# A change to a kernel

A Trainium2 kernel in raw Bass. Each change is traced through the code before it is run; then its result is given, and at the end why.

## The inputs

From the reference program:

~~~python
D_MODEL = 1024
BATCH = 1
SEQ = 512
DEPTH = 2
DEC_BATCH = 8
DEC_SEQ = 8
PAST_LEN = 1024
PAGE_SIZE = 128
N_A_LAYERS = (DEPTH + 1) // 2
N_C_LAYERS = DEPTH // 2
MIX_WIDTH = D_MODEL
S5_WIDTH = MIX_WIDTH // 2
S5_GROUP = 16
S5_GROUPS = S5_WIDTH // S5_GROUP
S5_STATE = 64
S5_DT_MIN = 0.001
S5_DT_MAX = 0.1
MOBA_HEADS = 8
MOBA_HEAD_DIM = (MIX_WIDTH - S5_WIDTH) // MOBA_HEADS
MOBA_BLOCK = 256
MOBA_TOPK = 3
MOBA_QCHUNK = 16
ROPE_THETA = 500000.0
ROPE_DIM = MOBA_HEAD_DIM // 4
HGRN_WIDTH = MIX_WIDTH // 2
HGRN_HEADS = 4
HGRN_HEAD_DIM = HGRN_WIDTH // HGRN_HEADS
HGRN_CHUNK = 64
SB_HEADS = 8
SB_HEAD_DIM = (MIX_WIDTH - HGRN_WIDTH) // SB_HEADS
SB_QBLOCK = 128
IN_A = S5_WIDTH + 3 * MOBA_HEADS * MOBA_HEAD_DIM
IN_C = 4 * HGRN_WIDTH + 3 * SB_HEADS * SB_HEAD_DIM
D_FF = 2816
CONV_W = 3
PLE_DIM = 256
POOL_NUM = 5
POOL_DEN = 4
EPS = 1e-6
NEG = -1e30
kernel_name = 'hybrid_s5_moba_hgrn2_stickbreak_step'
~~~

The reference program's inputs, by name, type and shape:

~~~text
x_prompt: float32 [1, 512, 1024]
x_sample: float32 [8, 8, 1024]
p_prompt: float32 [2, 1, 512, 256]
p_sample: float32 [2, 8, 8, 256]
cache_moba_k: float32 [1, 80, 128, 8, 64]
cache_moba_v: float32 [1, 80, 128, 8, 64]
state_s5_re: float32 [1, 8, 32, 64]
state_s5_im: float32 [1, 8, 32, 64]
state_hgrn: float32 [1, 8, 4, 128, 128]
cache_sb_k: float32 [1, 80, 128, 8, 64]
cache_sb_v: float32 [1, 80, 128, 8, 64]
state_ffn: float32 [2, 8, 2, 5632]
page_table: int32 [8, 8]
g_mix_pre: float32 [2, 1024]
g_mix_post: float32 [2, 1024]
g_ffn_pre: float32 [2, 1024]
g_ffn_post: float32 [2, 1024]
w_ffn_up: float32 [2, 1024, 5632]
w_ffn_conv: float32 [2, 3, 5632]
b_ffn_conv: float32 [2, 5632]
w_ffn_down: float32 [2, 2816, 1024]
w_ple_proj: float32 [2, 256, 1024]
w_ple_gate: float32 [2, 1024, 1024]
g_ple: float32 [2, 1024]
w_in_a: float32 [1, 1024, 2048]
w_out_a: float32 [1, 1024, 1024]
s5_a_re: float32 [1, 32, 64]
s5_a_im: float32 [1, 32, 64]
s5_log_dt: float32 [1, 32]
s5_b_re: float32 [1, 32, 64, 16]
s5_b_im: float32 [1, 32, 64, 16]
s5_c_re: float32 [1, 32, 16, 64]
s5_c_im: float32 [1, 32, 16, 64]
s5_d: float32 [1, 32, 16]
s5_w_glu: float32 [1, 512, 512]
s5_b_glu: float32 [1, 512]
w_in_c: float32 [1, 1024, 3584]
w_out_c: float32 [1, 1024, 1024]
hgrn_lb: float32 [2, 512]
g_hgrn_norm: float32 [1, 128]
~~~

## The kernel

This version passes the check below. Parts that the changes do not touch are left out, as marked.

~~~python
from contextlib import ExitStack
import concourse.bass as bass
import numpy as np
from concourse import mybir
F32 = mybir.dt.float32
F32R = mybir.dt.float32r
I32 = mybir.dt.int32
ALU = mybir.AluOpType
ACT = mybir.ActivationFunctionType
AXX = mybir.AxisListType.X
P = 128
D = 1024
KD = D // P
TP = 512
NB = 8
TS = 8
NS = NB * TS
T = TP + NS
HALF = T // 2
DEPTH = 2
# ... lines 21 to 36 left out
HH = 4
CL = 128
NCL = TP // CL
LEVELS = [64, 32, 16, 8, 4, 2, 1]
EPS = 1e-6
NEG = -1e30
ATT_SCALE = HD ** -0.5
# ... lines 44 to 49 left out
VEC = {}
# ... lines 51 to 54 left out
    VEC[_name] = _at
    _at += _n
NVEC = _at
CON = {"ident": 0, "ones": P, "rot": 2 * P, "tri": 3 * P}
NCON = 4 * P + NB
LCON = [{"cos": 0, "sin": T, "causal": 2 * T, "new": 2 * T + P},
        {"reset": 0, "level": T, "causal": T + 7 * 64, "new": T + 7 * 64 + P}]
NLCON = 2 * T + P + NB // 2 * NS
def build(nc, A):
    with ExitStack() as ctx:
        def sb(name, cols, dt=F32, parts=P):
            return ctx.enter_context(nc.sbuf_tensor("sb_" + name, [parts, cols], dt))
        def sem(name):
            return ctx.enter_context(nc.semaphore(name))
# ... lines 69 to 80 left out
        y_sb = sb2("y_sb", KD * T)
        con = sb("con", NCON)
        lcon = sb("lcon", NLCON)
        vec = sb("vec", DEPTH * NVEC)
# ... lines 85 to 88 left out
        psum = ctx.enter_context(nc.psum_tensor("psum", [P, 8, 512], F32))
# ... lines 90 to 104 left out
        ident, ones, rot, tri = (con[:, CON[x]:CON[x] + P] for x in ("ident", "ones", "rot", "tri"))
        eps_col = small[:, 0:1]
# ... lines 107 to 113 left out
        def vcol(layer, name, k=0):
            c = layer * NVEC + VEC[name] + k
            return vec[:, c:c + 1]
        pe_stage, act_stage, dve_stage = sem("pe_stage"), sem("act_stage"), sem("dve_stage")
# ... lines 118 to 125 left out
        dve_step, act_step = sem("dve_step"), sem("act_step")
        sq_ready, rs_ready = sem("sq_ready"), sem("rs_ready")
        part_sq, part_sum, prod_ready, late_norm = sem("part_sq"), sem("part_sum"), sem("prod_ready"), sem("late_norm")
        stored = sem("stored")
# ... lines 130 to 132 left out
            def do(self, ins):
                self.n += 1
                ins.then_inc(self.s, 1)
                self.eng.wait_ge(self.s, self.base + self.n)
# ... lines 137 to 264 left out
        def act_split_rhs(e, src, high, after=None):
# ... lines 266 to 287 left out
        def mm_split(e, out, w, x, kb, first=True, last=True, x_parts=None):
            for k in range(kb):
                if x_parts is not None:
                    e.eng.wait_ge(xl_ready, x_parts + k + 1)
                for half in range(2):
                    cols = slice(half * HALF, (half + 1) * HALF)
# ... lines 294 to 336 left out
        def act_rstd(e, t, cols, ready=None):
# ... lines 338 to 384 left out
        def dve_update(e, layer, gain, half, arrive=None, rs=True):
# ... lines 386 to 406 left out
        def act_split_half(e, src, high, half, after=None):
# ... lines 408 to 417 left out
        def mm_half(e, out, w, x, half, x_parts=None, ks=range(KD)):
# ... lines 419 to 626 left out
        def act_rope(e, acc):
            for m in range(9):
                if m < 8:
                    t = acc.next("act")
                    wait_filled(e, t)
                    e.eng.activation(halves(zqk[:, m, :]), pair(t.s), ACT.Copy).then_inc(copied["act"], 1)
# ... lines 633 to 659 left out
        kp_full, mt_zero = sem("kp_full"), sem("mt_zero")
        tables_ready, hin_ready, roped = sem("tables_ready"), sem("hin_ready"), sem("roped")
        mt_in = [sem("mt_in0"), sem("mt_in1")]
# ... lines 663 to 698 left out
        def act_s5_states(e, acc):
            for ri in range(2):
                for j in range(2):
                    t = acc.next("act")
                    wait_filled(e, t)
                    e.eng.activation(xw[ri][:, 8 * j:8 * j + 8, :].rearrange("p (b g) n -> p b (g n)", b=2),
                                     psum[:, 2 * t.s:2 * t.s + 2, :], ACT.Copy).then_inc(copied["act"], 1)
            for ri in range(2):
                for j in range(2):
                    t = acc.next("act")
                    wait_filled(e, t)
                    e.eng.activation(halves(hin[ri][:, 8 * j:8 * j + 8, :].rearrange("p g c -> p (g c)")), pair(t.s),
                                     ACT.Copy).then_inc(copied["act"], 1)
            for j in range(4):
# ... lines 713 to 717 left out
                e.eng.activation(kp[j % 2].rearrange("p (i g) n -> p g i n", g=2),
                                 psum[0:SC, 2 * t.s:2 * t.s + 2, :].rearrange("p g (i n) -> p g i n", i=4),
                                 ACT.Copy).then_inc(copied["act"], 1)
# ... lines 721 to 777 left out
        def sp_s5_kernels(ld):
            ld.sp.wait_ge(mt_zero, 1)
            for j in range(4):
                ld.sp.wait_ge(kp_full, j + 1)
# ... lines 782 to 824 left out
        def act_s5_out(e, acc):
            for what, j, t in s5_out_tiles(acc):
# ... lines 827 to 832 left out
                else:
                    e.eng.activation(y[:, j, :].rearrange("p (c b s) -> p b s c", b=2, s=4),
                                     pair(t.s).rearrange("p b (s c) -> p b s c", s=4),
                                     ACT.Copy).then_inc(copied["act"], 1)
# ... lines 837 to 843 left out
        def act_glu(e, acc):
            for m in range(4):
                t = acc.next("act")
                wait_filled(e, t)
                e.eng.activation(halves(sgate[:, m, :]), pair(t.s), ACT.Sigmoid, bias=vcol(0, "b_glu", m))\
# ... lines 849 to 880 left out
        def between(pieces, u, last, due):
            apart, units = due
            for x in range(u, 8 * NPAIR + 16) if u == last else [u]:
                for i, p in enumerate(pieces):
                    for d in units:
                        if apart * i + d == x:
                            next(p, None)
        kv_in = [sem(f"kv_in{i}") for i in range(4)]
        queries, k_used, v_used, z_copied, bias_ready, sw_ready, wt_full, wt_ready, rden_ready, o_scaled, ot_full, y_copied = (
# ... lines 890 to 903 stand in the diff
                            src = cache[bass.ds(ids[s][g], 1)]
                            src = src.rearrange("a p n -> p (a n)") if len(cache.shape) == 3 else \
                                src.rearrange("a p c n -> p (a c n)")
                            eng.dma_start(kv[at + s][:, g, :], src).then_inc(kv_in[at + s], 16)
            pair_of(0, NB * layer - 1 if layer else None)
            with eng.Fori(1, NPAIR) as i:
                pair_of(i, NB * layer - 1 + 2 * i)
        def pe_sample_pair(e, layer, i):
            pe = e.eng
            n = NPAIR * layer + i
            if i == 0:
                pe.wait_ge(queries, layer + 1)
            for s in range(2):
                pe.wait_ge(kv_in[s], 16 * NPG * (n + 1))
                keys = kv[s].rearrange("p g (c n) -> p g c n", c=4)
                for half in range(2):
                    for c in range(4):
                        last = pe.matmul(psum[32 * c:32 * c + 32, 5 + half, :], qz[:, c, i, s, :],
                                         keys[:, 4 * half:4 * half + 4, c, :], start=(s == 0), stop=(s == 1))
# ... lines 923 to 932 left out
            for g in range(NPG):
                pe.transpose(psum[:, 5 + g // 4, (g % 4) * P:(g % 4 + 1) * P], wz[:, g * P:(g + 1) * P], ident)
            pe.transpose(s_newt, wz[:, PAST:KEYS], ident).then_inc(wt_full, 1)
# ... lines 936 to 953 left out
        def act_turned(e, n):
# ... lines 955 to 959 left out
            act.activation(wt[0:NS, NPG, :], s_newt, ACT.Copy).then_inc(wt_ready, 1)
# ... lines 961 to 990 left out
        sco_ready, nmx_ready, prob_ready, pn_ready, ptr_ready, pt_ready, o_unit, o_copied = (
            sem(x) for x in ("sco_ready", "nmx_ready", "prob_ready", "pn_ready", "ptr_ready", "pt_ready", "o_unit", "o_copied"))
# ... lines 993 to 1026 left out
        def act_moba_prompt(e):
            act = e.eng
            def copy_out(c):
                act.wait_ge(o_unit, 8 * (c + 1))
                act.activation(y[:, 4 + c, 0:TP], psum[:, 4, :], ACT.Copy).then_inc(o_copied, 1)
            act.wait_ge(stored, 16 * 5)
            act.preload_act_table_set("natural_log_exp_and_others")
            samples = [act_moba_sample(e, i) for i in range(NPAIR)]
            for u in range(len(UNITS) + 1):
                if u < len(UNITS):
# ... lines 1037 to 1041 left out
                    act.activation(pb[u % 2][:, 0:n], psum[:, u % 2, 0:n], ACT.Exp, scale=ATT_SCALE,
                                   bias=stat[:, 2 + u % 2:3 + u % 2], accum_out=stat[:, 4 + u % 2:5 + u % 2])\
                       .then_inc(prob_ready, 1)
                if u >= 1:
# ... lines 1046 to 1049 left out
                    act.activation(ptb[(u - 1) % 2][:, 0:i + 1, :], psum[:, 2 + (u - 1) % 2, 0:P * (i + 1)]
                                   .rearrange("p (j n) -> p j n", j=i + 1), ACT.Copy).then_inc(pt_ready, 1)
# ... lines 1052 to 1056 left out
        def dve_moba_prompt(e):
            v, do = e.eng, e.st.do
            v.wait_ge(stored, 16 * 5)
# ... lines 1060 to 1093 left out
        def dve_moba_sample(e, i):
            v, do, w, m = e.eng, e.st.do, wz, sst
            tt = v.tensor_tensor
            sums, eq, late, pen, mx, nmx, bias, den = (m[:, 0:4], m[:, 4:8], m[:, 8:12], m[:, 12:16], m[:, 30:36],
# ... lines 1098 to 1101 left out
            new = lcon[:, LCON[0]["new"] + NS * i:LCON[0]["new"] + NS * (i + 1)]
            do(v.scalar_tensor_tensor(w[:, PAST:KEYS], s_new, ATT_SCALE, new, ALU.mult, ALU.add))
            blocks = psum[:, 5:7, :].rearrange("p b n -> p (b n)").rearrange("p (j x) -> p j x", j=4)
# ... lines 1105 to 1117 left out
            v.tensor_scalar(bias, pen, nmx, None, ALU.add).then_inc(bias_ready, 1)
# ... lines 1119 to 1134 left out
        fst_in, pt_in, pw_in = sem("fst_in"), sem("pt_in"), sem("pw_in")
        conv_a, conv_d, geg_ready, x_new = sem("conv_a"), sem("conv_d"), sem("geg_ready"), sem("x_new")
# ... lines 1137 to 1152 left out
        def sp_dense(ld, slot0, slabs_n, at, per=1):
# ... lines 1154 to 1309 left out
        def sp_up(ld, n0):
            sp = ld.sp
# ... lines 1312 to 1586 left out
        def sp_layer_end(ld, at, up_stage, pre):
# ... lines 1588 to 1594 left out
            for s in (pe_stage, act_stage, dve_stage):
                ld.sp.wait_ge(s, up_stage)
            plew_row = ld.row + KD
            for j in range(2):
                ld.sp.dma_start(plew[:, j], A["w8"][plew_row + j].rearrange("p (k n) -> p k n", k=KD)).then_inc(pw_in, 16)
# ... lines 1600 to 1612 left out
        def heads(at, n=T):
            return cut(at, HH * n).rearrange("p (h t) -> p h t", h=HH)
        qh, kh, bh, gh = (heads(take(HH * T)) for _ in range(4))
        vh = cut(take(4 * 512), 4 * 512).rearrange("p (i n) -> p i n", i=4)
        vhs = cut(take(512), 512)
        s0_at = take(NB * HH * P)
        s0 = cut(s0_at, NB * HH * P).rearrange("p (b h v) -> p b h v", b=NB, h=HH)
        sp_state = cut(take(HH * P), HH * P).rearrange("p (h v) -> p h v", h=HH)
        att_at = take(HH * NCL * P)
        att = cut(att_at, HH * NCL * P).rearrange("p (u t) -> p u t", t=CL)
        att_s = cut(take(HH * NS), HH * NS).rearrange("p (h t) -> p h t", h=HH)
        assert _c[0] <= 26300, _c[0]
        ex = a_sb[:, 0:HH * T].rearrange("p (h t) -> p h t", h=HH)
        qe = a_sb[:, HH * T:HH * T + HH * HALF].rearrange("p (h t) -> p h t", h=HH)
        kt = a_sb[:, HH * T:HH * T + 2048].rearrange("p (u d) -> p u d", d=P)
        kt_s = rstd[0:NS, 0:HH * P].rearrange("p (h d) -> p h d", h=HH)
        ke = y_sb[:, 0:HH * T].rearrange("p (h t) -> p h t", h=HH)
        lv_tmp = y_sb[:, HH * T:HH * T + 1024]
        lv_tmp_s = y_sb[0:NS, HH * T + 1024:HH * T + 1024 + HH * 32]
        vx = y_sb[0:NS, 0:HH * NB * P].rearrange("p (h b v) -> p h b v", h=HH, b=NB)
# ... lines 1633 to 1643 left out
        def pe_proj_c(e, acc):
            t = rows_tiles(acc)
            e.eng.wait_ge(x_new, 2 * KD * e.pre + KD)
            for g in range(2):
# ... lines 1648 to 1652 left out
                else:
                    wait_emptied(e, t["p"])
                    pe_squares(e, psum[:, 2 * t["p"].s, 0:HALF], 1, range(KD)).then_inc(acc_ready, 1)
# ... lines 1656 to 1690 left out
        def dve_proj_c(e, acc):
# ... lines 1692 to 1697 left out
            a0, a1 = (vec[:, NVEC + VEC[x]:NVEC + VEC[x] + 4] for x in ("lb0", "lb1"))
            do(tt(m, a0, a1, ALU.max))
            do(tt(e0, a0, m, ALU.subtract))
            do(tt(e1, a1, m, ALU.subtract))
# ... lines 1702 to 1708 left out
            do(tt(lb, lb, e0, ALU.subtract))
# ... lines 1710 to 1720 left out
            for m in range(20):
# ... lines 1722 to 1728 left out
                do(v.tensor_scalar(bh[:, i, :], kh[:, i, :], oml[:, i:i + 1], lb[:, i:i + 1], ALU.mult, ALU.add))
                do(v.tensor_scalar(kh[:, i, :], bh[:, i, :], -1.0, 1.0, ALU.mult, ALU.add))
        def sp_proj_c(ld, n):
            for j in range(4):
                ld.load(j, n + 9)
            for j in range(4):
                ld.load(4 + j, n + 12)
            sp_split_first(ld)
            sp_dense_split(ld, 20, n + 32)
        lf_ready, b_ready, dg_ready, ex_ready, exa_ready, qk_ready, lv_ready, kk_ready, kt_ready, ktc_ready = (
            sem(x) for x in ("lf_ready", "b_ready", "dg_ready", "ex_ready", "exa_ready", "qk_ready", "lv_ready", "kk_ready",
# ... lines 1740 to 1746 stand in the diff
                hh, c = divmod(u, NCL)
                pe.matmul(psum[:, u // 4, (u % 4) * P:(u % 4 + 1) * P], kh[:, hh, c * CL:(c + 1) * CL],
                          qh[:, hh, c * CL:(c + 1) * CL], start=True, stop=True)
            for hh in range(HH):
                last = pe.matmul(psum[0:NS, 4, hh * NS:(hh + 1) * NS], kh[:, hh, TP:T], qh[:, hh, TP:T],
# ... lines 1752 to 1934 stand in the diff
        DUE_C = {"pe": (8, (4, 7, 11, 12, 13, 14)), "act": (8, (8, 9, 10, 11)), "dve": (8, (8, 10, 13, 14))}
        zs_ready, zc_ready, nz_ready, l_ready, sp_ready, tt_ready, d_ready, w_ready, ow_ready, ocp_ready = (
            sem(x) for x in ("zs_ready", "zc_ready", "nz_ready", "l_ready", "sp_ready", "tt_ready", "d_ready", "w_ready",
                             "ow_ready", "ocp_ready"))
        SBU = [(hh, j) for hh in range(NH) for j in (3, 2, 1, 0)]
        def pe_sb_prompt(e):
            pe = e.eng
            samples = [pe_sample_pair(e, 1, i) for i in range(NPAIR)]
            for u in range(len(SBU) + 2):
# ... lines 1944 to 1950 left out
                if 1 <= u <= len(SBU):
# ... lines 1952 to 1958 left out
                    if j < 3:
                        pe.matmul(psum[:, 2 + b, P:n], tri, s_t[b][:, P:n], start=True, stop=False)
                        last = pe.matmul(psum[:, 2 + b, P:n], ones, r_t[b][:, P:n], start=False, stop=True)
                    last.then_inc(tt_ready, 1)
                if u >= 2:
# ... lines 1964 to 1968 left out
                    pe.matmul(psum[r0:r0 + 64, 4, j * P:TP], vt[:, j, hh * HD:(hh + 1) * HD], w_t[u % 2][:, 0:n],
                              start=(j == 3), stop=True, skip_group_check=True).then_inc(ow_ready, 1)
                between(samples, u, len(SBU) + 1, DUE_C["pe"])
        def act_sb_prompt(e):
            act = e.eng
            act.preload_act_table_set("natural_log_exp_and_others")
            def copy_out(c):
                act.wait_ge(ow_ready, 8 * (c + 1))
                act.activation(y[:, 4 + c, 0:TP], psum[:, 4, :], ACT.Copy).then_inc(ocp_ready, 1)
            samples = [act_sb_sample(e, i) for i in range(NPAIR)]
            for u in range(len(SBU) + 2):
                if 1 <= u <= len(SBU):
# ... lines 1981 to 1983 left out
                    act.activation(e_t[b][:, 0:n], e_t[b][:, 0:n], ACT.Ln, bias=one_col).then_inc(l_ready, 1)
                if u >= 2:
# ... lines 1986 to 1989 left out
                    act.activation(w_t[b][:, 0:n], w_t[b][:, 0:n], ACT.Exp).then_inc(w_ready, 1)
                if u < len(SBU):
# ... lines 1992 to 1995 left out
                    act.activation(z_t[b][:, 0:n], psum[:, b, 0:n], ACT.Copy, scale=ATT_SCALE).then_inc(zc_ready, 1)
# ... lines 1997 to 1999 left out
        def dve_sb_prompt(e):
# ... lines 2001 to 2005 left out
            for u in range(len(SBU) + 2):
                if u >= 2:
# ... lines 2008 to 2011 left out
                    tt(w_t[b][:, 0:n], z_t[b][:, 0:n], psum[:, 2 + b, 0:n], ALU.subtract).then_inc(d_ready, 1)
# ... lines 2013 to 2035 left out
        def act_sb_sample(e, i):
            act, z, x = e.eng, wz, we
            act.wait_ge(k_used, NB + 2 * i + 2)
            act.activation(z[:, 0:PAST].rearrange("p (a n) -> p a n", a=2), psum[:, 5:7, :], ACT.Copy,
                           scale=ATT_SCALE).then_inc(z_copied, 1)
# ... lines 2041 to 2043 left out
            act.activation(x, x, ACT.Ln, bias=one_col).then_inc(soft_ready, 1)
            yield
            act.wait_ge(sub_ready, i + 1)
            act.activation(z, z, ACT.Exp).then_inc(sw_ready, 1)
# ... lines 2048 to 2050 left out
        def dve_sb_sample(e, i):
# ... lines 2052 to 2055 left out
            new = lcon[:, LCON[1]["new"] + NS * i:LCON[1]["new"] + NS * (i + 1)]
            do(stt(z[:, PAST:KEYS], s_new, ATT_SCALE, new, ALU.mult, ALU.add))
# ... lines 2058 to 2062 left out
            do(v.tensor_tensor_scan(out=x[:, ::-1], data0=one_col.to_broadcast([P, KEYS]), data1=x[:, ::-1], initial=0.0,
                                    op0=ALU.mult, op1=ALU.add))
            tt(z, z, x, ALU.subtract).then_inc(sub_ready, 1)
            yield
            yield from dve_outputs(e, i, NPAIR + i, None)
        y_stored = sem("y_stored")
        @block.sync
        def _(sp):
            sp.dma_start(con[:, :], A["con"]).then_inc(con_in, 16)
            sp.dma_start(small[:, :], A["small"]).then_inc(con_in, 16)
            for k in range(KD):
                sp.dma_start(h[:, k], A["x"].rearrange("(k p) t -> p k t", p=P)[:, k]).then_inc(x_in[k], 16)
            sp.dma_start(vec[:, :], A["vec"]).then_inc(vec_in, 16)
            sp.dma_start(pages[0:1, :], A["pages"]).then_inc(pages_in, 16)
            sp.dma_start(lcon[:, :], A["lcon"][0]).then_inc(lcon_in, 16)
            for dst, name in S5_LOADS:
                sp.dma_start(dst, A[name]).then_inc(s5_in, 16)
            ld = Loader(sp)
            sp_proj_a(ld, 1)
            at = 1 + 29 + 12 + 8
            ld.load(0, at + 2)
            ld.load(1, at + 4)
            at += 4
            def after_keys():
                sp_split_first(ld)
                for s in (pe_stage, act_stage, dve_stage):
# ... lines 2089 to 2095 stand in the diff
            for s in (pe_stage, act_stage, dve_stage):
                sp.wait_ge(s, 3)
            sp.dma_start(lcon[:, :], A["lcon"][1]).then_inc(lcon_in, 16)
# ... lines 2099 to 2108 stand in the diff
                    sp.wait_ge(h_new, (10 + half) * KD + k + 1)
                    sp.dma_start(A["o_h"].rearrange("(k p) t -> p k t", p=P)[:, k, COLS[half]], h[:, k, COLS[half]])\
                        .then_inc(y_stored, 16)
            sp.wait_ge(y_stored, 16 * 2 * KD)
        @block.gpsimd
        def _(eng):
            def ended(stage):
                for s in (pe_stage, act_stage, dve_stage):
                    eng.wait_ge(s, stage)
            def store(dst, src):
                eng.dma_start(dst, src).then_inc(stored, 16)
# ... lines 2120 to 2127 left out
            ended(3)
            eng.dma_start(fst, A["ffn_st"][0]).then_inc(fst_in, 16)
            ended(4)
            store(A["o_ffn"][0], fo)
            ended(4)
            eng.dma_start(ptile, A["p"][0].rearrange("(k p) t -> p k t", p=P)).then_inc(pt_in, 16)
            ended(5)
            eng.wait_ge(stored, 16 * 6)
            eng.dma_start(s0, A["hgrn_st"]).then_inc(hg_in, 16)
# ... lines 2137 to 2144 stand in the diff
            eng.dma_start(fst, A["ffn_st"][1]).then_inc(fst_in, 16)
            ended(8)
            store(A["o_ffn"][1], fo)
            ended(8)
            eng.dma_start(ptile, A["p"][1].rearrange("(k p) t -> p k t", p=P)).then_inc(pt_in, 16)
            eng.wait_ge(stored, eng_stores[0])
        @block.scalar
        def _(eng):
            e, acc = Engine(eng, act_stage, act_step), Acc()
# ... lines 2154 to 2166 left out
            eng.wait_ge(stored, 16 * 6)
# ... lines 2168 to 2171 left out
            eng.wait_ge(stored, 16 * 11)
# ... lines 2173 to 2177 left out
        def _(eng):
            e, acc = Engine(eng, dve_stage, dve_step), Acc()
# ... lines 2180 to 2200 left out
            eng.wait_ge(stored, 16 * 6)
# ... lines 2202 to 2206 left out
            eng.wait_ge(stored, 16 * 11)
# ... lines 2208 to 2239 left out
def shape_constants():
    con = np.zeros((P, NCON), np.float32)
# ... lines 2242 to 2250 left out
    lcon = np.zeros((2, P, NLCON), np.float32)
# ... lines 2252 to 2260 left out
    kb, kt = np.divmod(np.arange(NS), TS)
    qs, qt = r // 16 % 2, r % TS
    same = kb[None, None, :] == 2 * np.arange(NB // 2)[None, :, None] + qs[:, None, None]
    def new(ok):
# ... lines 2265 to 2283 left out
def lay_out(x):
    A = {}
# ... lines 2286 to 2288 left out
    vec = np.zeros((P, DEPTH * NVEC), np.float32)
# ... lines 2290 to 2340 left out
def kernel(**inputs):
# ... lines 2342 to 2345 left out
    A = {n: nc.dram_tensor(n, v.shape, mybir.dt.from_np(v.dtype), kind="ExternalInput").ap() for n, v in arrays.items()}
    for n, shape in OUTS.items():
        A[n] = nc.dram_tensor(n, shape, F32, kind="ExternalOutput").ap()
    build(nc, A)
    r = run_bass_kernel_spmd(nc, [arrays], core_ids=[0]).results[0]
    def keys(v, n):
# ... lines 2352 to 2368 left out
~~~

## The check

Each version is built for the chip and then run in the instruction-level simulator with its race detector on. The run must end, and the outputs must be finite and agree with the reference within bounds. A version can fail by a data race, a semaphore race, a deadlock, NaN or inf, wrong values, a read of memory that it has not written, or a refusal by the build. The simulator fills memory that was never written with NaN and refuses most reads of bytes that still belong to an earlier tile. The race detector takes semaphore waits and drains, with what follows from them, as order. Queue order serves between TensorE's matmuls and transposes, except in the row-tile case below; on another engine it does not order a compute instruction's write after an earlier compute instruction's read, whatever the distance. It also counts as data races, when nothing orders them, two engines on one PSUM bank and 32-partition quadrant, reads included; two matmuls from different row tiles of one tiling mode into one bank and quadrant; and two Pool instructions in which different Q7 cores both read or both write the same 16 partitions, the cores being counted from each operand's start partition. A wait on an engine's compute instruction covers its earlier compute instructions. Most reads of SBUF or PSUM bytes last written under another tensor's name are refused, padding included.

## Change 1, to the kernel above

~~~diff
--- before.py
+++ after.py
@@ -890,14 +890,14 @@
             sem(x) for x in ("queries", "k_used", "v_used", "z_copied", "bias_ready", "sw_ready", "wt_full", "wt_ready",
                              "rden_ready", "o_scaled", "ot_full", "y_copied"))
         neg_ready, soft_ready, sub_ready = sem("neg_ready"), sem("soft_ready"), sem("sub_ready")
-        def sp_stream(eng, keys, values, layer, after_keys=None):
+        def sp_stream(eng, keys, values, layer, gate_at, gate):
             def pair_of(i, n):
                 ids = [[eng.value_load(pages[0:1, bass.ds((2 * i + s) * NPG + g, 1)], min_val=0,
                                        max_val=keys.shape[0] - 1) for g in range(NPG)] for s in range(2)]
                 for cache, at, used in ((keys, 0, k_used), (values, 2, v_used)):
-                    if at == 2 and n is None:
-                        after_keys()
                     for s in range(2):
+                        if at + s == gate_at and isinstance(i, int):
+                            gate()
                         if n is not None:
                             eng.wait_ge(used, n + s)
                         for g in range(NPG):
@@ -1740,7 +1740,12 @@
                              "kt_ready", "ktc_ready"))
         st_mm, st_new, vx_ready, sk_mm, sk_new, os_ready, oc_ready, osq_ready, ors_ready = (
             sem(x) for x in ("st_mm", "st_new", "vx_ready", "sk_mm", "sk_new", "os_ready", "oc_ready", "osq_ready", "ors_ready"))
-        hg_in = sem("hg_in")
+        hg_in, exb_ready, qx_ready = sem("hg_in"), sem("exb_ready"), sem("qx_ready")
+        GROUPS = (slice(0, 2), slice(2, 4))
+        def level_bank(i, g):
+            return (5 if i % 2 == 0 else 0) + g
+        def sample_bank(i, g):
+            return ((7, 4) if i % 2 == 0 else (2, 3))[g]
         def pe_hgrn(e):
             pe = e.eng
             for u in range(16):
@@ -1752,183 +1757,213 @@
                                  start=True, stop=True)
             last.then_inc(dg_ready, 1)
             for i, w in enumerate(LEVELS):
-                pe.wait_ge(qk_ready, i + 1)
-                b0 = 5 if i % 2 == 0 else 0
-                for u in range(16):
+                for g in range(2):
+                    pe.wait_ge(qk_ready, 2 * i + g + 1)
+                    for u in range(8):
+                        hh, c = 2 * g + u // NCL, u % NCL
+                        last = pe.matmul(psum[:, level_bank(i, g), u * 64:(u + 1) * 64], ke[:, hh, c * CL:(c + 1) * CL],
+                                         qe[:, hh, c * 64:(c + 1) * 64], start=True, stop=True)
+                    if w <= TS // 2:
+                        for hh in (2 * g, 2 * g + 1):
+                            last = pe.matmul(psum[0:NS, sample_bank(i, g), hh * 32:(hh + 1) * 32], ke[:, hh, TP:T],
+                                             qe[:, hh, 256:288], start=True, stop=True)
+                    last.then_inc(lv_ready, 1)
+            for g in range(2):
+                pe.wait_ge(kk_ready, g + 1)
+                for u in range(8 * g, 8 * g + 8):
                     hh, c = divmod(u, NCL)
-                    last = pe.matmul(psum[:, b0 + u // 8, (u % 8) * 64:(u % 8 + 1) * 64], ke[:, hh, c * CL:(c + 1) * CL],
-                                     qe[:, hh, c * 64:(c + 1) * 64], start=True, stop=True)
-                if w <= TS // 2:
-                    for hh in range(HH):
-                        last = pe.matmul(psum[0:NS, b0 + 2, hh * 32:(hh + 1) * 32], ke[:, hh, TP:T],
-                                         qe[:, hh, 256:288], start=True, stop=True)
-                last.then_inc(lv_ready, 1)
-            pe.wait_ge(kk_ready, 1)
-            for u in range(16):
-                hh, c = divmod(u, NCL)
-                pe.transpose(psum[:, u // 4, (u % 4) * P:(u % 4 + 1) * P], ke[:, hh, c * CL:(c + 1) * CL], ident)
-            for hh in range(HH):
-                last = pe.transpose(psum[0:NS, 4, hh * P:(hh + 1) * P], ke[:, hh, TP:T], ident)
-            last.then_inc(kt_ready, 1)
-            pe.wait_ge(ktc_ready, 1)
-            for c in range(NCL):
+                    pe.transpose(psum[:, u // 4, (u % 4) * P:(u % 4 + 1) * P], ke[:, hh, c * CL:(c + 1) * CL], ident)
+                for hh in (2 * g, 2 * g + 1):
+                    last = pe.transpose(psum[0:NS, 4, hh * P:(hh + 1) * P], ke[:, hh, TP:T], ident)
+                last.then_inc(kt_ready, 1)
+            def states(c):
                 for hh in range(HH):
                     last = pe.matmul(psum[:, 5 + c % 2, hh * P:(hh + 1) * P], kt[:, NCL * hh + c, :],
                                      vh[:, c, hh * P:(hh + 1) * P], start=True, stop=True)
                 last.then_inc(st_mm, 1)
+            def out_of(hh, c):
+                return psum[:, hh, c * CL:(c + 1) * CL]
+            pe.wait_ge(ktc_ready, 2)
+            states(0)
+            for hh in range(HH):
+                for c in range(NCL):
+                    pe.matmul(out_of(hh, c), vh[:, c, hh * P:(hh + 1) * P], att[:, NCL * hh + c, :], start=(c == 0),
+                              stop=(c == 0), skip_group_check=True)
+            pe.wait_ge(ktc_ready, 3)
+            for hh in range(HH):
+                pe.matmul(psum[:, 4, hh * NS:(hh + 1) * NS], vhs[0:NS, hh * P:(hh + 1) * P], att_s[0:NS, hh, :],
+                          start=(hh == 0), stop=False, skip_group_check=True)
+            pe.wait_ge(hg_in, 16)
+            pe.wait_ge(qx_ready, 1)
+            for c in range(NCL):
+                if c + 1 < NCL:
+                    if c:
+                        pe.wait_ge(st_new, c)
+                    states(c + 1)
                 if c:
                     pe.wait_ge(st_new, c)
-                for hh in range(HH):
-                    o = psum[:, hh, c * CL:(c + 1) * CL]
-                    last = pe.matmul(o, vh[:, c, hh * P:(hh + 1) * P], att[:, NCL * hh + c, :], start=True, stop=(c == 0))
-                    if c:
-                        last = pe.matmul(o, sp_state[:, hh, :], qh[:, hh, c * CL:(c + 1) * CL], start=False, stop=True)
-                last.then_inc(os_ready, 1)
-            pe.wait_ge(hg_in, 16)
-            for hh in range(HH):
+                    for hh in range(HH):
+                        last = pe.matmul(out_of(hh, c), sp_state[:, hh, :], qh[:, hh, c * CL:(c + 1) * CL], start=False,
+                                         stop=True, skip_group_check=True)
+                    last.then_inc(os_ready, 1)
                 for b in range(NB):
-                    o = psum[:, 4, hh * NS + b * TS:hh * NS + (b + 1) * TS]
-                    pe.matmul(o, vhs[0:NS, hh * P:(hh + 1) * P], att_s[0:NS, hh, b * TS:(b + 1) * TS],
-                              start=True, stop=False)
-                    last = pe.matmul(o, s0[:, b, hh, :], qh[:, hh, TP + b * TS:TP + (b + 1) * TS],
-                                     start=False, stop=True)
+                    last = pe.matmul(psum[:, 4, c * NS + b * TS:c * NS + (b + 1) * TS], s0[:, b, c, :],
+                                     qh[:, c, TP + b * TS:TP + (b + 1) * TS], start=False, stop=True, skip_group_check=True)
             last.then_inc(os_ready, 1)
+            def sample_state(hh):
+                for g in range(2):
+                    last = pe.matmul(psum[:, (5, 6, 7, 4)[2 * (hh % 2) + g], :], kt_s[:, hh, :], vx[:, hh, 4 * g:4 * g + 4, :],
+                                     start=True, stop=True)
+                last.then_inc(sk_mm, 1)
+            def norm_sums(g):
+                pe.wait_ge(osq_ready, g + 1)
+                for i, hh in enumerate((2 * g, 2 * g + 1)):
+                    for half in range(2):
+                        last = pe.matmul(psum[:, 2 * i + half, 0:HALF], ones, bh[:, hh, half * HALF:(half + 1) * HALF],
+                                         start=True, stop=True)
+                last.then_inc(ors_ready, 1)
             pe.wait_ge(vx_ready, 1)
             pe.wait_ge(st_new, NCL)
-            for hh in range(HH):
-                b0 = 5 if hh % 2 == 0 else 0
-                if hh == 1:
-                    pe.wait_ge(oc_ready, 1)
-                if hh >= 2:
-                    pe.wait_ge(sk_new, hh - 1)
-                for g in range(2):
-                    last = pe.matmul(psum[:, b0 + g, :], kt_s[:, hh, :],
-                                     vx[:, hh, 4 * g:4 * g + 4, :], start=True, stop=True)
-                last.then_inc(sk_mm, 1)
-            pe.wait_ge(osq_ready, 1)
-            pe.wait_ge(sk_new, HH)
-            for hh in range(HH):
-                for half in range(2):
-                    last = pe.matmul(psum[:, 2 * hh + half, 0:HALF], ones, bh[:, hh, half * HALF:(half + 1) * HALF],
-                                     start=True, stop=True)
-            last.then_inc(ors_ready, 1)
+            sample_state(0)
+            pe.wait_ge(oc_ready, 2)
+            sample_state(1)
+            norm_sums(0)
+            pe.wait_ge(sk_new, 1)
+            sample_state(2)
+            pe.wait_ge(sk_new, 2)
+            sample_state(3)
+            pe.wait_ge(exa_ready, 2 * len(LEVELS) + 3)
+            norm_sums(1)
         def act_hgrn(e):
             act = e.eng
             act.preload_act_table_set("natural_log_exp_and_others")
-            act.activation(bh, bh, ACT.Ln).then_inc(lf_ready, 1)
+            for g in GROUPS:
+                act.activation(bh[:, g, :], bh[:, g, :], ACT.Ln).then_inc(lf_ready, 1)
             for i, w in enumerate(LEVELS):
-                act.wait_ge(ex_ready, i + 1)
-                x = ex if w <= TS // 2 else ex[:, :, 0:TP]
-                act.activation(x, x, ACT.Exp).then_inc(exa_ready, 1)
-            act.wait_ge(qk_ready, len(LEVELS))
-            act.activation(ex, bh, ACT.Exp)
-            act.wait_ge(ex_ready, len(LEVELS) + 1)
-            act.activation(ke, ke, ACT.Exp).then_inc(exa_ready, 1)
-            act.wait_ge(kt_ready, 1)
-            act.activation(kt.rearrange("p (b u) d -> p b (u d)", b=4), psum[:, 0:4, :], ACT.Copy)
+                for n, g in enumerate(GROUPS):
+                    act.wait_ge(ex_ready, 2 * i + n + 1)
+                    x = ex[:, g, :] if w <= TS // 2 else ex[:, g, 0:TP]
+                    act.activation(x, x, ACT.Exp).then_inc(exa_ready, 1)
+            for n, g in enumerate(GROUPS):
+                act.wait_ge(ex_ready, 2 * len(LEVELS) + n + 1)
+                act.activation(ke[:, g, :], ke[:, g, :], ACT.Exp).then_inc(exa_ready, 1)
+            act.activation(ex, bh, ACT.Exp).then_inc(exb_ready, 1)
+            for n in range(2):
+                act.wait_ge(kt_ready, n + 1)
+                act.activation(kt[:, 8 * n:8 * n + 8, :].rearrange("p (b u) d -> p b (u d)", b=2), psum[:, 2 * n:2 * n + 2, :],
+                               ACT.Copy).then_inc(ktc_ready, 1)
             act.activation(kt_s, psum[0:NS, 4, :].rearrange("p (h d) -> p h d", h=HH), ACT.Copy).then_inc(ktc_ready, 1)
-            act.wait_ge(os_ready, NCL + 1)
-            act.activation(kh[:, :, 0:TP], psum[:, 0:4, :], ACT.Copy)
-            act.activation(kh[:, :, TP:T], psum[:, 4, 0:HH * NS].rearrange("p (h t) -> p h t", h=HH), ACT.Copy)\
-               .then_inc(oc_ready, 1)
-            act.wait_ge(oc_ready, 1)
-            act.activation(bh, kh, ACT.Square).then_inc(osq_ready, 1)
-            act.wait_ge(ors_ready, 1)
-            e.st.do(act.activation(ex.rearrange("p h (a n) -> p (h a) n", a=2), psum[:, :, 0:HALF], ACT.Ln,
-                                   scale=1.0 / P, bias=eps_col))
-            act.activation(ex, ex, ACT.Exp, scale=-0.5).then_inc(exa_ready, 1)
+            act.wait_ge(os_ready, NCL)
+            for g in GROUPS:
+                act.activation(kh[:, g, 0:TP], psum[:, g, :], ACT.Copy)
+                act.activation(kh[:, g, TP:T], psum[:, 4, g.start * NS:g.stop * NS].rearrange("p (h t) -> p h t", h=2),
+                               ACT.Copy).then_inc(oc_ready, 1)
+            for n, g in enumerate(GROUPS):
+                act.wait_ge(oc_ready, n + 1)
+                act.activation(bh[:, g, :], kh[:, g, :], ACT.Square).then_inc(osq_ready, 1)
+            for n, g in enumerate(GROUPS):
+                act.wait_ge(ors_ready, n + 1)
+                act.wait_ge(sk_new, 2 * n + 2)
+                e.st.do(act.activation(ex[:, g, :].rearrange("p h (a n) -> p (h a) n", a=2), psum[:, 0:4, 0:HALF], ACT.Ln,
+                                       scale=1.0 / P, bias=eps_col))
+                act.activation(ex[:, g, :], ex[:, g, :], ACT.Exp, scale=-0.5).then_inc(exa_ready, 1)
         def dve_hgrn(e):
             v, do = e.eng, e.st.do
             tt = v.tensor_tensor
             L = LCON[1]
             do(v.memset(ke, 0.0))
-            v.wait_ge(lf_ready, 1)
             for hh in range(HH):
+                v.wait_ge(lf_ready, hh // 2 + 1)
                 do(v.tensor_tensor_scan(out=bh[:, hh, :], data0=lcon[:, L["reset"]:L["reset"] + T], data1=bh[:, hh, :],
                                         initial=0.0, op0=ALU.mult, op1=ALU.add))
-            def add_diagonal():
+            def add_diagonal(g):
                 v.wait_ge(dg_ready, 1)
-                do(tt(att, psum[:, 0:4, :].rearrange("p b n -> p (b n)").rearrange("p (u t) -> p u t", t=CL),
-                      ident.unsqueeze(1).to_broadcast([P, 16, CL]), ALU.mult))
-                do(tt(att_s[0:NS], psum[0:NS, 4, 0:HH * NS].rearrange("p (h t) -> p h t", h=HH),
-                      ident[0:NS, 0:NS].unsqueeze(1).to_broadcast([NS, HH, NS]), ALU.mult))
-            def add_level(i):
+                do(tt(att[:, 8 * g:8 * g + 8, :], psum[:, 2 * g:2 * g + 2, :].rearrange("p b (u t) -> p (b u) t", t=CL),
+                      ident.unsqueeze(1).to_broadcast([P, 8, CL]), ALU.mult))
+                do(tt(att_s[0:NS, GROUPS[g], :], psum[0:NS, 4, 2 * g * NS:(2 * g + 2) * NS].rearrange("p (h t) -> p h t", h=2),
+                      ident[0:NS, 0:NS].unsqueeze(1).to_broadcast([NS, 2, NS]), ALU.mult))
+            def add_level(i, g):
                 w = LEVELS[i]
-                b0 = 5 if i % 2 == 0 else 0
-                mask = lcon[:, L["level"] + 64 * i:L["level"] + 64 * (i + 1)]
-                v.wait_ge(lv_ready, i + 1)
-                do(tt(lv_tmp.rearrange("p (u j) -> p u j", j=64),
-                      psum[:, b0:b0 + 2, :].rearrange("p b n -> p (b n)").rearrange("p (u j) -> p u j", j=64),
-                      mask.unsqueeze(1).to_broadcast([P, 16, 64]), ALU.mult))
-                right = att.rearrange("p u (n x) -> p (u n) x", x=2 * w)[:, :, w:]
-                do(tt(right, right, lv_tmp.rearrange("p (n x) -> p n x", x=w), ALU.add))
+                mask = lcon[:, L["level"] + 64 * i:L["level"] + 64 * (i + 1)].bitcast(I32)
+                v.wait_ge(lv_ready, 2 * i + g + 1)
+                do(v.copy_predicated(
+                    att[:, 8 * g:8 * g + 8, :].rearrange("p u (n x) -> p u n x", x=2 * w)[:, :, :, w:],
+                    mask.rearrange("p (n x) -> p n x", x=w).unsqueeze(1).to_broadcast([P, 8, 64 // w, w]),
+                    psum[:, level_bank(i, g), :].rearrange("p (u n x) -> p u n x", u=8, x=w)))
                 if w <= TS // 2:
-                    do(tt(lv_tmp_s.rearrange("p (h j) -> p h j", j=32),
-                          psum[0:NS, b0 + 2, 0:HH * 32].rearrange("p (h j) -> p h j", j=32),
-                          mask[0:NS, 0:32].unsqueeze(1).to_broadcast([NS, HH, 32]), ALU.mult))
-                    right = att_s[0:NS].rearrange("p h (n x) -> p (h n) x", x=2 * w)[:, :, w:]
-                    do(tt(right, right, lv_tmp_s.rearrange("p (n x) -> p n x", x=w), ALU.add))
+                    do(v.copy_predicated(
+                        att_s[0:NS, GROUPS[g], :].rearrange("p h (n x) -> p h n x", x=2 * w)[:, :, :, w:],
+                        mask[0:NS, 0:32].rearrange("p (n x) -> p n x", x=w).unsqueeze(1).to_broadcast([NS, 2, 32 // w, w]),
+                        psum[0:NS, sample_bank(i, g), 64 * g:64 * g + 64].rearrange("p (h n x) -> p h n x", h=2, x=w)))
             for i, w in enumerate(LEVELS):
                 cols = T if w <= TS // 2 else TP
-                def blocks(z):
-                    return z[:, :, 0:cols].rearrange("p h (n x) -> p h n x", x=2 * w)
-                bb, xx = blocks(bh), blocks(ex)
-                ref = bb[:, :, :, w - 1:w].to_broadcast([P, HH, cols // (2 * w), w])
-                do(tt(xx[:, :, :, w:], bb[:, :, :, w:], ref, ALU.subtract))
-                tt(xx[:, :, :, 0:w], ref, bb[:, :, :, 0:w], ALU.subtract).then_inc(ex_ready, 1)
-                if i:
-                    add_level(i - 1)
-                else:
-                    add_diagonal()
-                v.wait_ge(exa_ready, i + 1)
-                do(tt(qe[:, :, 0:cols // 2].rearrange("p h (n x) -> p h n x", x=w), blocks(qh)[:, :, :, w:],
-                      xx[:, :, :, w:], ALU.mult))
-                last = tt(blocks(ke)[:, :, :, 0:w], blocks(kh)[:, :, :, 0:w], xx[:, :, :, 0:w], ALU.mult)
-                last.then_inc(qk_ready, 1)
-                v.wait_ge(qk_ready, i + 1)
-            add_level(len(LEVELS) - 1)
-            for z, n, at in ((bh[:, :, 0:TP], CL, 0), (bh[:, :, TP:T], TS, TP)):
-                k = (TP if at == 0 else NS) // n
-                zz = z.rearrange("p h (n x) -> p h n x", x=n)
-                last = tt(ke[:, :, at:at + k * n].rearrange("p h (n x) -> p h n x", x=n),
-                          zz[:, :, :, n - 1:n].to_broadcast([P, HH, k, n]), zz, ALU.subtract)
-            last.then_inc(ex_ready, 1)
-            v.wait_ge(exa_ready, len(LEVELS) + 1)
-            do(tt(qh, qh, ex, ALU.mult))
-            tt(ke, ke, kh, ALU.mult).then_inc(kk_ready, 1)
-            v.wait_ge(ktc_ready, 1)
+                def blocks(z, g):
+                    return z[:, GROUPS[g], 0:cols].rearrange("p h (n x) -> p h n x", x=2 * w)
+                for g in range(2):
+                    bb, xx = blocks(bh, g), blocks(ex, g)
+                    ref = bb[:, :, :, w - 1:w].to_broadcast([P, 2, cols // (2 * w), w])
+                    do(tt(xx[:, :, :, w:], bb[:, :, :, w:], ref, ALU.subtract))
+                    tt(xx[:, :, :, 0:w], ref, bb[:, :, :, 0:w], ALU.subtract).then_inc(ex_ready, 1)
+                for g in range(2):
+                    if i:
+                        add_level(i - 1, g)
+                    else:
+                        add_diagonal(g)
+                    xx = blocks(ex, g)
+                    v.wait_ge(exa_ready, 2 * i + g + 1)
+                    do(tt(qe[:, GROUPS[g], 0:cols // 2].rearrange("p h (n x) -> p h n x", x=w), blocks(qh, g)[:, :, :, w:],
+                          xx[:, :, :, w:], ALU.mult))
+                    tt(blocks(ke, g)[:, :, :, 0:w], blocks(kh, g)[:, :, :, 0:w], xx[:, :, :, 0:w], ALU.mult)\
+                        .then_inc(qk_ready, 1)
+                v.wait_ge(qk_ready, 2 * i + 2)
+            for g, hs in enumerate(GROUPS):
+                add_level(len(LEVELS) - 1, g)
+                for z, n, at in ((bh[:, hs, 0:TP], CL, 0), (bh[:, hs, TP:T], TS, TP)):
+                    k = (TP if at == 0 else NS) // n
+                    zz = z.rearrange("p h (n x) -> p h n x", x=n)
+                    last = tt(ke[:, hs, at:at + k * n].rearrange("p h (n x) -> p h n x", x=n),
+                              zz[:, :, :, n - 1:n].to_broadcast([P, 2, k, n]), zz, ALU.subtract)
+                last.then_inc(ex_ready, 1)
+            for g, hs in enumerate(GROUPS):
+                v.wait_ge(exa_ready, 2 * len(LEVELS) + g + 1)
+                tt(ke[:, hs, :], ke[:, hs, :], kh[:, hs, :], ALU.mult).then_inc(kk_ready, 1)
+            v.wait_ge(exb_ready, 1)
+            tt(qh, qh, ex, ALU.mult).then_inc(qx_ready, 1)
             blk = con[0:NS, 4 * P:4 * P + NB]
-            for hh in range(HH):
-                last = tt(vx[:, hh, :, :], vhs[0:NS, hh * P:(hh + 1) * P].unsqueeze(1).to_broadcast([NS, NB, P]),
-                          blk.unsqueeze(2).to_broadcast([NS, NB, P]), ALU.mult)
-            last.then_inc(vx_ready, 1)
             for c in range(NCL):
                 v.wait_ge(st_mm, c + 1)
                 if c:
-                    v.wait_ge(os_ready, c + 1)
-                for hh in range(HH):
-                    new = psum[:, 5 + c % 2, hh * P:(hh + 1) * P]
-                    if c == 0:
-                        last = v.tensor_copy(sp_state[:, hh, :], new)
-                    else:
+                    v.wait_ge(os_ready, c)
+                if c == 0:
+                    v.tensor_copy(sp_state, psum[:, 5, :].rearrange("p (h v) -> p h v", h=HH)).then_inc(st_new, 1)
+                else:
+                    for hh in range(HH):
                         last = v.scalar_tensor_tensor(sp_state[:, hh, :], sp_state[:, hh, :],
-                                                      ex[:, hh, (c + 1) * CL - 1:(c + 1) * CL], new, ALU.mult, ALU.add)
-                last.then_inc(st_new, 1)
+                                                      ex[:, hh, (c + 1) * CL - 1:(c + 1) * CL],
+                                                      psum[:, 5 + c % 2, hh * P:(hh + 1) * P], ALU.mult, ALU.add)
+                    last.then_inc(st_new, 1)
                 v.wait_ge(st_new, c + 1)
-            v.wait_ge(os_ready, NCL + 1)
+                if c == 0:
+                    v.wait_ge(ktc_ready, 3)
+                last = tt(vx[:, c, :, :], vhs[0:NS, c * P:(c + 1) * P].unsqueeze(1).to_broadcast([NS, NB, P]),
+                          blk.unsqueeze(2).to_broadcast([NS, NB, P]), ALU.mult)
+            last.then_inc(vx_ready, 1)
+            v.wait_ge(os_ready, NCL)
             for hh in range(HH):
-                b0 = 5 if hh % 2 == 0 else 0
                 v.wait_ge(sk_mm, hh + 1)
                 for b in range(NB):
                     at = TP + (b + 1) * TS - 1
+                    bank = (5, 6, 7, 4)[2 * (hh % 2) + b // 4]
                     last = v.scalar_tensor_tensor(s0[:, b, hh, :], s0[:, b, hh, :], ex[:, hh, at:at + 1],
-                                                  psum[:, b0 + b // 4, (b % 4) * P:(b % 4 + 1) * P], ALU.mult, ALU.add)
+                                                  psum[:, bank, (b % 4) * P:(b % 4 + 1) * P], ALU.mult, ALU.add)
                 last.then_inc(sk_new, 1)
-            v.wait_ge(exa_ready, len(LEVELS) + 2)
-            g = vec[:, NVEC + VEC["g_hgrn"]:NVEC + VEC["g_hgrn"] + 1]
-            f = "p h t -> p (h t)"
-            do(v.scalar_tensor_tensor(y_sb[:, 0:HH * T], kh.rearrange(f), g, ex.rearrange(f), ALU.mult, ALU.mult))
-            do(tt(y_sb[:, 0:HH * T], y_sb[:, 0:HH * T], gh.rearrange(f), ALU.mult))
+            v.wait_ge(sk_mm, HH)
+            g_col = vec[:, NVEC + VEC["g_hgrn"]:NVEC + VEC["g_hgrn"] + 1]
+            for g, hs in enumerate(GROUPS):
+                v.wait_ge(exa_ready, 2 * len(LEVELS) + 3 + g)
+                out = y_sb[:, 2 * g * T:(2 * g + 2) * T].rearrange("p (h t) -> p h t", h=2)
+                do(v.scalar_tensor_tensor(out, kh[:, hs, :], g_col, ex[:, hs, :], ALU.mult, ALU.mult))
+                do(tt(out, out, gh[:, hs, :], ALU.mult))
         z_t, e_t, s_t, r_t = ([cut(unit_at + (2 * j + i) * 512, 512) for i in range(2)] for j in range(4))
         w_t = [cut(unit_at + 4096, 512), rstd[:, 0:512]]
         assert unit_at + 4096 + 512 <= 26300
@@ -2089,7 +2124,7 @@
                     sp.wait_ge(s, 2)
             sp.wait_ge(pages_in, 16)
             sp.wait_ge(acc_ready, 1 + 8 + 12 + 5 + 16)
-            sp_stream(sp, A["moba_k"], A["moba_v"], 0, after_keys)
+            sp_stream(sp, A["moba_k"], A["moba_v"], 0, 2, after_keys)
             for k in range(KD):
                 sp.dma_start(h[:, k], A["x"].rearrange("(k p) t -> p k t", p=P)[:, k]).then_inc(x_in[k], 16)
             at = sp_layer_end(ld, at, 4, True)
@@ -2099,10 +2134,13 @@
             sp_proj_c(ld, at)
             at += 32
             sp_split_first(ld)
+            def after_recurrence():
+                for s in (pe_stage, act_stage, dve_stage):
+                    sp.wait_ge(s, 6)
+                sp.wait_ge(stored, 16 * 11)
             for s in (pe_stage, act_stage, dve_stage):
-                sp.wait_ge(s, 6)
-            sp.wait_ge(stored, 16 * 11)
-            sp_stream(sp, A["sb_k"], A["sb_v"], 1)
+                sp.wait_ge(s, 5)
+            sp_stream(sp, A["sb_k"], A["sb_v"], 1, 1, after_recurrence)
             sp_layer_end(ld, at, 8, False)
             for half in range(2):
                 for k in range(KD):
@@ -2137,8 +2175,9 @@
             store(A["o_sk"], zqk[:, 4:8, :])
             store(A["o_sv"][0:TP].rearrange("(i p) n -> p i n", p=P), vt)
             store(A["o_sv"][TP:T], vs[0:NS, :])
-            ended(6)
+            eng.wait_ge(st_new, NCL)
             store(A["o_hg"][:, 0:HH, :], sp_state)
+            eng.wait_ge(sk_new, HH)
             store(A["o_hg"][:, HH:, :].rearrange("p (b h) v -> p b h v", b=NB), s0)
             ended(7)
             eng.wait_ge(stored, 16 * 11)
~~~

### Trace

1. Hunks in order.
 - `sp_stream`: the hook becomes `gate_at, gate`, called before slot `at + s == gate_at` while `i` is a Python int.
 - New semaphores `exb_ready`, `qx_ready`; `GROUPS`, `level_bank`, `sample_bank`.
 - `pe_hgrn`, `act_hgrn`, `dve_hgrn`: work is split into head pairs, level masking becomes `copy_predicated` on `att`/`att_s`, intra-chunk matmuls come first, sample states use banks (5,6) and (7,4), norm sums reuse banks 0-3 twice.
 - SP: layer 0 gates at slot 2; layer 1 waits for stage 5, loads `kv[0]`, then gates on stage 6 and `stored` 16*11.
 - Pool: `ended(6)` becomes `st_new >= NCL` and `sk_new >= HH`.

2. Layer 0 stream: is the hook still called once, in place? With at=2, s=0 and i=0 it fires before the first value page; in the `Fori` body `i` is not an int. Same place as before.

3. Level semaphores. DVE increments `ex_ready` twice per level, ACT `exa_ready` twice, DVE `qk_ready` twice, PE `lv_ready` twice. At i=0, g=0: `ex_ready` 1, `exa_ready` 1, `qk_ready` 1, `lv_ready` 1. At i=3, g=1: all 8. At i=6, g=1: all 14. Each wait is `2 * i + g + 1`, so the numbers match.

4. Does DVE overwrite `ke` or `qe` of a pair that PE still reads? Level i+1 calls `add_level(i, g)` first, which waits `lv_ready, 2 * i + g + 1`, that pair's last matmul. `ex` is rewritten only after `v.wait_ge(qk_ready, 2 * i + 2)`. No overlap remains.

5. PSUM during the levels. Diagonals use 0-3 and 4. Level 1 enters bank 0 at `qk_ready` 3, after both `add_diagonal` calls completed under `do`. For i=4 the banks are 5,7 then 6,4; for i=5 they are 0,2 then 1,3; for i=6 again 5,7 then 6,4. While PE writes i=5, g=0 (0,2), DVE reads at most i=4, g=1 (6,4). While PE writes i=6, g=1 (6,4), DVE reads (5,7). Level 6 reaches bank 5 at `qk_ready` 13, long after level 4's reads. No bank has two engines.

6. Is the predicated copy the same value as multiply and add? `add_diagonal` writes zeros off the diagonal. Earlier code added `psum * mask` into the right halves; a strict level entry pairs a left row with a right column of one block, so each entry belongs to one level and no diagonal entry is masked. The mask constants' lines are left out; taken as 0/1 they are zero or nonzero as int32 too. Shapes at w=64: `[P, 8, 1, 64]` on all three; at w=1: `[P, 8, 64, 1]`. Sample slice `64 * g` matches heads 2g, 2g+1 at 32 columns each. One PSUM input, SBUF mask and output at partition 0: the Trainium skill allows a Vector instruction one PSUM tensor input.

7. After the levels. ACT's wait on `qk_ready` is gone. What orders `ke` and `ex`? `ke` differences follow `add_level(6, g)`, hence PE's reads; ACT waits `ex_ready` 15 and 16. `ex = exp(bh)` follows those, and `ex_ready` 15 lies behind `qk_ready` 14, so DVE's reads of `ex` are over. `exa_ready` reaches 16 here. `qh * ex` waits `exb_ready`, and PE takes `qh` after `qx_ready`.

8. Transposes. `kk_ready` 1 follows both `add_level(6, *)`, so banks 0,1 and 4 are free. ACT reads 0,1 while PE may write 2,3 and 4; bank 4 is read after `kt_ready` 2. `ktc_ready` counts 1, 2, 3. `kt` lies over `qe`, whose PE reads precede the transposes. `vx` lies over `ke` in `y_sb`; its first write waits `ktc_ready` 3, after every transpose.

9. Accumulation in banks 0-3: c=0 has start, which clears the whole bank's bits, as the Trainium skill's PSUM page states. Chunks 1-3 without start then overwrite and set bits; the later `sp_state` matmul adds. Could another start intervene? `states` goes to 5 and 6 only. In bank 4 only hh=0 starts, after `ktc_ready` 3; heads 1-3 overwrite clear bits, and `s0` products add. Closed by `start=(c == 0)` and `start=(hh == 0)`.

10. State loop: PE issues `states(0)`, `states(1)`, giving `st_mm` 2. DVE c=0 gives `st_new` 1. PE c=1: `states(2)` into bank 5 after `st_new` 1, then output, `os_ready` 1. DVE c=1 needs `os_ready` 1 and gives `st_new` 2. PE c=2 writes bank 6 after that. At c=3: `st_new` 3, `os_ready` 3; the final sample product makes 4 = NCL. The output of chunk c uses the state of chunks below c. No cycle.

11. Tail. `sample_state(0)` in 5,6 needs `st_new` 4. `sample_state(1)` in 7,4 needs `oc_ready` 2, after ACT read bank 4. `sample_state(2)` follows `sk_new` 1, `sample_state(3)` `sk_new` 2. `norm_sums(0)` fills 0-3; ACT reads them and sets `exa_ready` 17; `norm_sums(1)` waits 17. ACT's wait for `sk_new` 2 or 4 needs only `sk_mm` already issued ahead of the matching block, so there is no deadlock. That wait also keeps Ln off `ex` while DVE scales `s0`.

12. Does ACT's Square into `bh` race ACT's own earlier read in `exp(bh)`? Queue order does not serve, but `exb_ready`, `qx_ready`, `os_ready` and ACT's wait on it form a chain. `kh` writes follow DVE's reads through `kk_ready` and `os_ready`. Final `y_sb` writes wait `sk_mm` 4, after PE's reads of `vx`.

13. Pool stores: `st_new` 4 covers the last write of `sp_state`, `sk_new` 4 that of `s0`. The store count still reaches 11.

14. Early `kv[0]`: it now loads during stage 6, after `k_used` 7 and stage 5. Does it share bytes with anything stage 6 touches? The definition of `kv` is left out. The gate placed before slot 1 holds only the later buffers; the printed lines neither confirm nor deny an overlap. The waits do not cycle, and page counts per slot are unchanged.

15. Weighing: no printed line yields a fault. The riskiest recurrence access is PE's second use of banks 0-3, closed by `pe.wait_ge(exa_ready, 2 * len(LEVELS) + 3)`. The remaining risk is the place of `kv[0]`, a possible data race, and whether the builder takes `copy_predicated` with these operands. The forecast is a pass.

Verdict before the run: it passes the check (chance of passing: 77 in 100).

### Result

The version passed the check. It also gave the right result on a Trainium2 chip.

## Why change 1 passed

A near version failed with a data race:

~~~text
PsumBankConflict: PSUM bank conflict (core 0): DVE READ(psum) and the earlier PE WRITE(psum) both use PSUM bank 7, partitions 0-31, and nothing orders them: the earlier instruction is PE instruction #6592 and engine DVE is only synchronized with PE instructions through #6582.
Prior Instruction I-14624 :  PE Matmult out=[dt.float32@psum_set+3680:[[4096, 64], [1, 32]]] in=[dt.float32@sb_a_sb_set+3424:[[4608, 128], [1, 32]], dt.float32@sb_y_sb_set+2240:[[4608, 128], [1, 64]]] start_tensor_calc=True stop_tensor_calc=True tile_size=(128, 64) tile_position=(0, 0)  update:S[lv_ready]++1
[cut]
~~~

From that version to this one:

~~~diff
--- before.py
+++ after.py
@@ -1745,6 +1745,6 @@
         def level_bank(i, g):
             return (5 if i % 2 == 0 else 0) + g
-        def sample_bank(i):
-            return 7 if i % 2 == 0 else 2
+        def sample_bank(i, g):
+            return ((7, 4) if i % 2 == 0 else (2, 3))[g]
         def pe_hgrn(e):
             pe = e.eng
@@ -1766,5 +1766,5 @@
                     if w <= TS // 2:
                         for hh in (2 * g, 2 * g + 1):
-                            last = pe.matmul(psum[0:NS, sample_bank(i), hh * 32:(hh + 1) * 32], ke[:, hh, TP:T],
+                            last = pe.matmul(psum[0:NS, sample_bank(i, g), hh * 32:(hh + 1) * 32], ke[:, hh, TP:T],
                                              qe[:, hh, 256:288], start=True, stop=True)
                     last.then_inc(lv_ready, 1)
@@ -1798,6 +1798,6 @@
             for c in range(NCL):
                 if c + 1 < NCL:
-                    if c == 1:
-                        pe.wait_ge(st_new, 1)
+                    if c:
+                        pe.wait_ge(st_new, c)
                     states(c + 1)
                 if c:
@@ -1895,5 +1895,5 @@
                         att_s[0:NS, GROUPS[g], :].rearrange("p h (n x) -> p h n x", x=2 * w)[:, :, :, w:],
                         mask[0:NS, 0:32].rearrange("p (n x) -> p n x", x=w).unsqueeze(1).to_broadcast([NS, 2, 32 // w, w]),
-                        psum[0:NS, sample_bank(i), 64 * g:64 * g + 64].rearrange("p (h n x) -> p h n x", h=2, x=w)))
+                        psum[0:NS, sample_bank(i, g), 64 * g:64 * g + 64].rearrange("p (h n x) -> p h n x", h=2, x=w)))
             for i, w in enumerate(LEVELS):
                 cols = T if w <= TS // 2 else TP
@@ -1933,6 +1933,6 @@
             for c in range(NCL):
                 v.wait_ge(st_mm, c + 1)
-                if c >= 2:
-                    v.wait_ge(os_ready, c - 1)
+                if c:
+                    v.wait_ge(os_ready, c)
                 if c == 0:
                     v.tensor_copy(sp_state, psum[:, 5, :].rearrange("p (h v) -> p h v", h=HH)).then_inc(st_new, 1)
~~~

The easiest place to break is the level loop. PE fills head pair 1's levels while DVE may still be reading pair 0's results of the same level. Both sides use partitions from 0, so the two pairs need different banks for the 128-row level products and for the sample products.

`level_bank` adds `g`, and `return ((7, 4) if i % 2 == 0 else (2, 3))[g]` does the same for samples. PE writing 6 and 4 therefore meets DVE reading only 5 and 7, or 1 and 3 against 0 and 2. Returning to a bank two levels later waits on `qk_ready`, which follows DVE's earlier reads.

The near version gave both pairs `return 7 if i % 2 == 0 else 2`. Its message names a PE write at offset 3680, which is bank 7 column 96, so `hh` = 3, pair 1. It raises `lv_ready`, and DVE is synchronised only through ten PE instructions earlier. One pair's batch at these levels is 8 + 2 = 10 matmuls, so DVE had waited only for pair 0. The DVE read is likely pair 0's sample `copy_predicated`; the message does not name the line.

The rule is in the checker's terms and on the PSUM page: two engines may not be on one bank and quadrant, disjoint columns included. The run on the chip also gave right results.

The trace in hindsight. Step 5 decided it: it listed (5,7) then (6,4), (0,2) then (1,3), and found PE and DVE on different banks, exactly where the near version raced. It spelled out level 6; level 4 pairs the same way. Recounted: `qk_ready` 14, `exa_ready` 16 and 17, `os_ready` 4 and the bank numbers all hold. Step 6 rested on unseen mask constants, step 13 on unseen stores, and step 14 on the unseen place of `kv`. The simulator pass settles these for the tested inputs, and that the builder takes `copy_predicated`; the correct chip result is separate evidence. The closing step called the second use of banks 0-3 riskiest; the sample banks were the place that had actually failed.

To carry over. When a PE-to-DVE hand-over is split into halves with their own semaphore counts, check that each half's PSUM outputs, small side products included, sit in a different bank or quadrant from the half still being read, or that a wait orders the two.
